# A change to a kernel

A Trainium2 kernel in Tile. Each change is traced through the code before it is run; then its result is given, and at the end why.

## The inputs

From the reference program:

~~~python
D_MODEL = 2048
BATCH = 1
SEQ = 256
DEPTH = 1
MIX_WIDTH = D_MODEL
DIFF_WIDTH = MIX_WIDTH // 2
MLA_WIDTH = MIX_WIDTH - DIFF_WIDTH
DIFF_HEAD_DIM = 64
DIFF_V_DIM = 2 * DIFF_HEAD_DIM
DIFF_HEADS = DIFF_WIDTH // DIFF_V_DIM
DIFF_ROT_DIM = DIFF_HEAD_DIM // 4
ROPE_THETA = 500000.0
LAMBDA_INIT_STD = 0.1
MLA_V_DIM = 128
MLA_HEADS = MLA_WIDTH // MLA_V_DIM
MLA_NOPE_DIM = 128
MLA_ROPE_DIM = 64
MLA_ROPE_THETA = 10000.0
Q_LORA_RANK = D_MODEL // 4
KV_LORA_RANK = D_MODEL // 8
D_FF = 4 * D_MODEL
Q_BLOCK = 128
NORM_EPS = 1e-6
N_MOD = 6
DIFF_Q_COLS = DIFF_HEADS * 2 * DIFF_HEAD_DIM
DIFF_K_COLS = DIFF_HEADS * 2 * DIFF_HEAD_DIM
DIFF_V_COLS = DIFF_HEADS * DIFF_V_DIM
IN_COLS = DIFF_Q_COLS + DIFF_K_COLS + DIFF_V_COLS + Q_LORA_RANK + KV_LORA_RANK + MLA_ROPE_DIM
FOX_HEADS = 8
FOX_HEAD_DIM = 128
FOX_WIDTH = FOX_HEADS * FOX_HEAD_DIM
NSA_HEADS = 8
NSA_KV_GROUPS = 2
NSA_HPG = NSA_HEADS // NSA_KV_GROUPS
NSA_QK_DIM = 192
NSA_V_DIM = 128
CMP_BLOCK = 32
def setup_inputs(seed=0):
    out = dict(first_inputs(seed))
    for name, value in second_inputs(seed + 1).items():
        if name != "x":
            out[name + "_2"] = value
    return out
def setup_inputs(seed=0):
    import zlib
    import numpy as np
    out = dict(_drawn_inputs(seed))
    spreads = {}
    factors = {'g_norm_mix': 8.0,
     'lambda_q1': 200.0,
     'lambda_k1': 64.0,
     'lambda_q2': 8.0,
     'lambda_k2': 8.0,
     'g_diff_sub': 6.597,
     'g_q_a': 8.0,
     'g_kv_a': 8.0,
     'g_norm_ffn': 3.283,
     'norm_attn_2': 5.527,
     'fox_f_bias_2': 64.0,
     'fox_q_gain_2': 8.0,
     'fox_k_gain_2': 8.0,
     'nsa_q_gain_2': 8.0,
     'nsa_kc_gain_2': 8.0,
     'nsa_ks_gain_2': 8.0,
     'nsa_kw_gain_2': 8.0,
     'cmp_pe_k_2': 8.0,
     'cmp_pe_v_2': 42.794,
     'norm_ffn_2': 4.033}
    for name, (base, spread) in spreads.items():
        noise = np.random.default_rng([zlib.crc32(name.encode()), seed]).standard_normal(out[name].shape)
        drawn = base * np.exp(spread * noise) if base else spread * noise
        out[name] = __import__('jax').numpy.asarray(drawn.astype(out[name].dtype))
    for name, factor in factors.items():
        out[name] = (out[name] * factor).astype(out[name].dtype)
    return out
~~~

## The kernel

This version passes the check below. Parts that the changes do not touch are left out, as marked.

~~~python
from contextlib import ExitStack
import numpy as np
import concourse.bass as bass
import concourse.tile as tile
from concourse import mybir
from concourse._compat import with_exitstack
F32 = mybir.dt.float32
F32R = mybir.dt.float32r
BF16 = mybir.dt.bfloat16
I32 = mybir.dt.int32
AF = mybir.ActivationFunctionType
OP = mybir.AluOpType
AX = mybir.AxisListType
P = 128
T = 256
D = 2048
# ... lines 17 to 19 left out
SPLIT_BUFS = 4
MORE_RAW = 2
# ... lines 22 to 27 left out
        self.hi, self.lo = hi, lo
    def __getitem__(self, idx):
        return HL(self.hi[idx], self.lo[idx])
class Kernel:
# ... lines 32 to 36 left out
        self.wraw = pool("wraw", RAW_BUFS)
        self.whl = pool("whl", SPLIT_BUFS)
        self.xp = pool("xp", 1)
        self.ap_ = pool("ap", 1)
# ... lines 41 to 48 left out
        self.done = set()
        self.now = 0
        self.budget = 2
        self.ahead = 2
    def acc(self):
        return self.ps_acc.tile([P, 512], F32, tag="acc", name="acc")
    def trp(self):
        return self.ps_tr.tile([P, 512], F32, tag="tr", name="tr")
    def att(self):
        return self.ps_at.tile([P, 512], F32, tag="at", name="at")
    def tiny(self, tag, n, dt=F32, bufs=None):
        return self.sm.tile([P, n], dt, tag=tag, name=tag, bufs=bufs)
    def s(self, name, lo=0, hi=None, rows=P):
        o, n = self.offs[name]
        return self.small[0:rows, o + lo:o + (n if hi is None else hi)]
# ... lines 64 to 74 left out
        for _ in range(3):
# ... lines 76 to 89 left out
    def mean_rsqrt(self, ss, n, count, tag, pool=False):
        ms = self.tiny("ms", n)
        self.nc.vector.tensor_scalar(ms, ss, 1.0 / count, EPS, op0=OP.mult, op1=OP.add)
        return self.rsqrt(ms, n, tag, pool)
    def split(self, dst, src, scale=None):
# ... lines 95 to 101 left out
    def hl_tile(self, pool, shape, tag, bufs=None):
        hi = pool.tile(shape, F32R, tag=tag + "h", name=tag + "h", bufs=bufs)
        lo = pool.tile(shape, F32R, tag=tag + "l", name=tag + "l", bufs=bufs)
        return HL(hi, lo)
    def mm3(self, out, x, w, start, stop):
        mm = self.nc.tensor.matmul
        mm(out, lhsT=x.hi, rhs=w.hi, start=start, stop=False)
        mm(out, lhsT=x.hi, rhs=w.lo, start=False, stop=False)
        mm(out, lhsT=x.lo, rhs=w.hi, start=False, stop=stop)
    def T(self, out, in_):
        n = in_.shape[0]
        self.nc.tensor.transpose(out, in_, self.ident[0:n, 0:n])
    def start_stream(self, plan):
        self.plan = plan
# ... lines 116 to 118 left out
        self.raw = {}
# ... lines 120 to 128 left out
            t = pool.tile([P, 1024], F32, tag="raw", name="raw")
# ... lines 130 to 133 left out
    def split_next(self):
        e = self.plan[self.split_ptr]
        nk, n = e["nk"], e["nk"] * e["w"]
        raw, pool = self.raw.pop(self.split_ptr)
        src = raw[:, :n]
        if e["kind"] != "w":
            self.ada_part(e, src)
        else:
            hi = self.whl.tile([P, 1024], F32R, tag="wh", name="wh")
            lo = self.whl.tile([P, 1024], F32R, tag="wl", name="wl")
# ... lines 144 to 149 left out
    def run_ada(self, q):
        while ("shift_m", q) not in self.done or ("scale_m", q) not in self.done:
            self.split_next()
    def split_ahead(self):
        while len(self.ready) < self.ahead and self.split_ptr < len(self.plan):
            self.split_next()
    def get(self):
        self.split_ahead()
        while self.plan[self.use_ptr]["kind"] != "w":
            self.use_ptr += 1
        self.use_ptr += 1
        return self.ready.pop(self.use_ptr - 1)
    def ada_part(self, e, src):
        v = self.nc.vector
# ... lines 164 to 184 stand in the diff
            self.ada_sum = self.tiny("ada_sum", 8)
# ... lines 186 to 200 stand in the diff
        return g
    def rows(self, cols, g, js=range(4)):
        for j in js:
            ps = self.trp()
            for i in range(4):
                kt = j * 4 + i
                self.nc.tensor.matmul(ps[:, i * P:(i + 1) * P],
                                      lhsT=cols[:, kt:kt + 1].to_broadcast([P, P]), rhs=self.ident,
                                      start=True, stop=True)
            self.nc.scalar.activation(g[:, j * 512:(j + 1) * 512], ps, AF.Copy)
    def add(self, gen, delay=1):
        f = [self.now + delay, gen]
        self.fillers.append(f)
        return f
# ... lines 215 to 219 left out
    def tick(self):
        self.now += 1
        self.step()
# ... lines 223 to 231 left out
    def ensure(self, *keys):
        for k in keys:
            start = self.now
            while k not in self.done:
                assert self.fillers and self.now < start + 1000, k
                if not self.step():
                    self.now += 1
# ... lines 239 to 242 left out
    def wait_for(self, *keys):
        while any(k not in self.done for k in keys):
            yield 1
    def linear(self, groups, w, evac, acc=None, first=True, last=True, needs={}):
        acc = acc or [self.acc(), self.acc()]
        n = len(groups)
        for g, xs in enumerate(groups):
# ... lines 250 to 261 left out
    def halves_of(self, X, kts):
        kts = list(kts)
        return [[X[:, kts[i]], X[:, kts[i + 1]]] for i in range(0, len(kts), 2)]
# ... lines 265 to 274 left out
        self.ones = self.const.tile([P, P], F32, name="ones")
# ... lines 276 to 278 left out
        self.mod = {k: self.const.tile([P, 16], F32, name=k)
                    for k in ("shift_m", "scale_m", "gate_m", "shift_f", "scale_f", "gate_f")}
        c = self.s("c")
        self.silu_row = self.adap.tile([P, D], F32, name="silu_row", bufs=1)
        self.silu_c = self.const.tile([P, 16], F32, name="silu_c")
# ... lines 284 to 286 left out
    def load_x(self):
        self.x = self.xp.tile([P, 2, D], F32, tag="x", name="x")
        for tt in range(2):
            self.nc.scalar.dma_start(self.x[:, tt], self.a["x"][0, tt * P:(tt + 1) * P, :])
    def rope_tables(self, pool):
# ... lines 292 to 298 left out
        for tt in range(2):
# ... lines 300 to 318 left out
        self.cos_m = self.const.tile([P, 2, 64], F32, name="cos_m")
        self.sin_m = self.const.tile([P, 2, 64], F32, name="sin_m")
# ... lines 321 to 327 left out
    def rope(self, x, cos, sin, slots, tmp):
# ... lines 329 to 337 left out
    def sumsq_chunk(self, src, ss):
        junk = self.junkp.tile([P, 512], F32, tag="junk", name="junk")
        self.nc.scalar.activation(junk[:, :src.shape[1]], src, AF.Square, accum_out=ss)
    def x_hat(self, kg, r, xh):
        for tt in range(2):
            self.nc.vector.tensor_scalar(xh[:, tt], self.x[:, tt, kg * 512:(kg + 1) * 512], r[:, tt:tt + 1], None,
                                         op0=OP.mult)
    def x_hat_T(self, b, xh):
        ps = self.trp()
        for i in range(2):
            for tt in range(2):
                self.T(ps[:, i * T + tt * P:i * T + (tt + 1) * P], xh[:, tt, (b * 2 + i) * P:(b * 2 + i + 1) * P])
        return ps.rearrange("p (i t) -> p i t", i=2)
    def modulate(self, A, kt, n, src, which, h):
        for i in range(n):
            k = kt + i
            self.nc.vector.tensor_scalar(h[:, i], src[:, i], self.mod["scale_" + which][:, k:k + 1],
                                         self.mod["shift_" + which][:, k:k + 1], op0=OP.mult, op1=OP.add)
        self.split(A[:, kt:kt + n], h)
    def new_A(self):
        return self.hl_tile(self.ap_, [P, 16, T], "A")
    def lam(self):
# ... lines 360 to 362 left out
        sq = self.tiny("lam_s", 2, bufs=1)
        for i in range(2):
            nc.vector.scalar_tensor_tensor(j, self.s("lam", i * 128, i * 128 + 64), 1.0,
                                           self.s("lam", i * 128 + 64, i * 128 + 128),
                                           op0=OP.mult, op1=OP.mult, accum_out=sq[:, i:i + 1])
        nc.scalar.activation(e, sq, AF.Exp)
        self.neglam = self.const.tile([P, 1], F32, name="neglam")
        nc.vector.tensor_sub(self.neglam, e[:, 1:2], e[:, 0:1])
# ... lines 371 to 549 stand in the diff
        yield 1
        ps = self.att()
        for tt in range(2):
            o = ps[:, tt * T:(tt + 1) * T]
            mm(o, lhsT=qn[:, h, tt * P:(tt + 1) * P], rhs=kn[:, h], start=True, stop=False)
            mm(o, lhsT=qr[:, h // 2, tt * P:(tt + 1) * P], rhs=kr[:, h % 2], start=False, stop=True)
        E = wp.tile([P, 512], F32, tag="E", name="E", bufs=4)
# ... lines 557 to 559 left out
        for tt in range(2):
# ... lines 561 to 564 left out
        r = self.tiny("r", 2)
        v.reciprocal(r, s)
        for tt in range(2):
            c = slice(tt * T, (tt + 1) * T)
            nc.scalar.activation(E[:, c], E[:, c], AF.Copy, scale=r[:, tt:tt + 1])
        yield 2
        PT = wp.tile([P, 512], F32, tag="PT", name="PT", bufs=3)
# ... lines 572 to 582 stand in the diff
        mm = nc.tensor.matmul
        tmp = wp.tile([P, 2, 4, 16], F32, tag="rt", name="rt", bufs=2)
        for tt in range(2):
            self.rope(pj[:, tt, 0:256].rearrange("p (s d) -> p s d", s=4)[:, :, 0:16],
                      self.cos_d[:, tt], self.sin_d[:, tt], 4, tmp)
        yield 2
        ps = self.trp()
# ... lines 590 to 600 left out
        for tt in range(2):
# ... lines 602 to 605 left out
        for tt in range(2):
            E = wp.tile([P, 2, T], F32, tag="E", name="E", bufs=4)
# ... lines 608 to 615 left out
        for tt in range(2):
# ... lines 617 to 625 left out
        po = self.att()
        ss = self.tiny("ssd", 2)
        for tt in range(2):
# ... lines 629 to 632 left out
        on = wp.tile([P, 2, P], F32, tag="on", name="on", bufs=2)
        for tt in range(2):
            nc.scalar.activation(on[:, tt], po[:, tt * P:(tt + 1) * P], AF.Copy, scale=r1[:, 2 * tt:2 * tt + 1])
        for tt in range(2):
            junk = wp.tile([P, P], F32, tag="jk", name="jk", bufs=1)
            nc.scalar.activation(junk, on[:, tt], AF.Square, accum_out=ss[:, tt:tt + 1])
        r = self.mean_rsqrt(ss, 2, 128, "r_d", True)
        yield 3
        for tt in range(2):
            nc.scalar.activation(on[:, tt], on[:, tt], AF.Copy, scale=r[:, tt:tt + 1])
        yield 1
        ps = self.trp()
        for tt in range(2):
            self.T(ps[:, tt * P:(tt + 1) * P], on[:, tt])
        nc.scalar.activation(O[:, h], ps[:, 0:T], AF.Copy, scale=self.g08)
# ... lines 648 to 693 stand in the diff
                c = slice(j * 512, (j + 1) * 512)
                v.tensor_mul(tmp, acc, gm[:, c])
# ... lines 696 to 711 stand in the diff
        es.close()
        return r
    def ffn1(self, r):
        nc, v = self.nc, self.nc.vector
        es = ExitStack()
        fp = es.enter_context(self.tc.tile_pool(name="ffn1", bufs=1))
        self.junkp = fp
        A = self.new_A()
        def prep():
            xhs = [fp.tile([P, 2, 512], F32, tag="m", name="xh", bufs=2) for kg in range(2)]
            self.x_hat(0, r, xhs[0])
            for kg in range(4):
                while ("scale_f", kg) not in self.done or ("shift_f", kg) not in self.done:
                    yield 1
                for b in range(2):
                    hh = fp.tile([P, 2, T], F32, tag="rl", name="hh", bufs=2)
                    ps = self.x_hat_T(b, xhs[kg])
                    if b == 0 and kg < 3:
                        if kg > 0:
                            xhs.append(fp.tile([P, 2, 512], F32, tag="m", name="xh", bufs=2))
# ... lines 732 to 736 left out
        allk = self.halves_of(A, range(16))
# ... lines 738 to 741 left out
        def ev1(c, m):
            def ev(acc, tt):
                if tt == 0:
                    m.append(fp.tile([P, 2, 512], F32, tag="m", name="m", bufs=2))
                    new_mid(c)
                rl = fp.tile([P, 512], F32, tag="rl", name="rl", bufs=2)
                nc.scalar.activation(rl, acc, AF.Relu)
                v.scalar_tensor_tensor(m[0][:, tt], acc, 0.0, rl, op0=OP.max, op1=OP.mult)
# ... lines 750 to 754 left out
        def ff1_start():
            accs = [[self.acc(), self.acc()], [self.acc(), self.acc()], [self.att(), self.att()]]
# ... lines 757 to 765 left out
        last = {}
        ss = self.tiny("ssl", 16, bufs=1)
        gf = fp.tile([P, D], F32, name="gfin")
        def ff2(b):
            self.ensure(("mid", 2 * b))
            groups = self.halves_of(mids[2 * b], range(4)) + self.halves_of(mids[2 * b + 1], range(4))
# ... lines 772 to 868 left out
        ss = self.tiny("ssh", 2 * n)
        for tt in range(2):
# ... lines 871 to 876 left out
        for tt in range(2):
# ... lines 878 to 898 left out
        ps = self.trp()
# ... lines 900 to 908 left out
        raw = self.junkp.tile([P, nt, 48], F32, tag="Fraw", name="Fraw", bufs=1)
# ... lines 910 to 929 left out
        acc = self.acc()
# ... lines 931 to 946 left out
        ps = self.trp()
# ... lines 948 to 952 left out
        po = self.att()[0:48, 0:n]
# ... lines 954 to 960 left out
        ss = self.tiny("ssc", 1, bufs=1)
        v.memset(ss, 1.0)
        nc.scalar.activation(kc, po, AF.Square, accum_out=ss[0:48])
        r = self.mean_rsqrt(ss, 1, 192, "r_c")
        nc.scalar.activation(kc, po, AF.Copy, scale=r[0:48])
        yield
        ps = self.trp()
# ... lines 968 to 996 left out
        sc = -float(192.0 ** -0.5)
# ... lines 998 to 1010 left out
    def nsa_head(self, h, qT, t, O, wp):
# ... lines 1012 to 1016 left out
        yield from self.wait_for(("nq", h // 2), "kc", "vc", "ks", "kw")
# ... lines 1018 to 1029 left out
        for tt in range(2):
# ... lines 1031 to 1033 left out
        E = wp.tile([P, 768], F32, tag="En", name="En", bufs=2)
# ... lines 1035 to 1037 left out
        ev = lambda tt, br: (E[:, br * P:(br + 1) * P] if tt == 0
                             else E[:, T + br * T:T + (br + 1) * T])
# ... lines 1040 to 1045 left out
        for tt in range(2):
# ... lines 1047 to 1054 left out
        for i, (tt, k) in enumerate(((0, 1), (0, 2), (1, 1), (1, 2), (0, 0), (1, 0))):
# ... lines 1056 to 1072 left out
        po = self.att()
# ... lines 1074 to 1080 left out
    def fox_head(self, h, pj, lf, ci, O, wp):
# ... lines 1082 to 1085 left out
        ps = self.att()
# ... lines 1087 to 1093 left out
        ps = self.trp()
# ... lines 1095 to 1102 left out
        ps = self.att()
        mm(ps[:, 0:T], lhsT=qT[:, P:T], rhs=kT, start=True, stop=True)
        mm(ps[:, T:384], lhsT=qT[:, 0:P], rhs=kT[:, 0:P], start=True, stop=True)
        E = wp.tile([P, 384], F32, tag="En", name="Ef", bufs=2)
# ... lines 1107 to 1122 left out
        po = self.att()
# ... lines 1124 to 1127 left out
    def block2(self, A):
        nc, v = self.nc, self.nc.vector
        es = ExitStack()
        bp = es.enter_context(self.tc.tile_pool(name="b2", bufs=1))
# ... lines 1132 to 1149 left out
        allk = self.halves_of(A, range(16))
        r12 = self.r12
        with ExitStack() as ec:
            cp = ec.enter_context(self.tc.tile_pool(name="cmp", bufs=1))
# ... lines 1154 to 1190 left out
                def ev(acc, tt):
                    nc.scalar.activation(pj[:, tt], acc, AF.Copy, scale=r12[:, tt:tt + 1])
# ... lines 1193 to 1208 left out
        wp = ea.enter_context(self.tc.tile_pool(name="wp2", bufs=1))
        self.junkp = wp
        O = self.hl_tile(bp, [P, 16, T], "O2")
# ... lines 1212 to 1217 left out
            def ev(acc, tt):
                nc.scalar.activation(pj[:, tt], acc, AF.Copy, scale=r12[:, tt:tt + 1])
# ... lines 1220 to 1234 left out
            def ev(acc, tt):
                nc.scalar.activation(pj[:, tt], acc, AF.Copy, scale=r12[:, tt:tt + 1])
# ... lines 1237 to 1240 left out
        held = self.linear(allk, 512, None)
# ... lines 1242 to 1268 left out
        ss = self.tiny("ss8", 8, bufs=2)
        self.junkp = mp
# ... lines 1271 to 1273 left out
            def ev(acc, tt):
                v.tensor_add(self.x[:, tt, c], acc, self.x[:, tt, c])
                self.sumsq_chunk(self.x[:, tt, c], ss[:, tt * 4 + j:tt * 4 + j + 1])
# ... lines 1277 to 1290 left out
    def ffn2(self, A, r):
        nc, v = self.nc, self.nc.vector
        es = ExitStack()
        fp = es.enter_context(self.tc.tile_pool(name="ffn2", bufs=1))
        allk = self.halves_of(A, range(16))
# ... lines 1296 to 1307 left out
        def down(cs, last):
            self.ensure(*[("mid2", c) for c in cs])
            groups = []
            for c in cs:
                groups += self.halves_of(mids.pop(c), range(4))
            for j in range(4):
                cc = slice(j * 512, (j + 1) * 512)
                def ev(acc, tt):
                    v.tensor_add(self.x[:, tt, cc], acc, self.x[:, tt, cc])
                    if last:
                        nc.scalar.dma_start(self.out[0, tt * P:(tt + 1) * P, cc], self.x[:, tt, cc])
# ... lines 1319 to 1328 left out
    def make_plan(self):
        a = self.a
        def tiles(name, nk, w, idx=None):
            ap = a[name]
            return [{"kind": "w", "ap": ap[i], "nk": nk, "w": w}
                    for i in (idx if idx is not None else range(ap.shape[0]))]
        def ada(sec, js=range(4)):
# ... lines 1336 to 1338 left out
        def mix(main, side, n_main, n_side):
            out = []
            while main or side:
                out += main[:n_main] + side[:n_side]
                main, side = main[n_main:], side[n_side:]
            return out
        def even(main, side):
            out, k = [], 0
            for i, t in enumerate(main):
                out.append(t)
                n = (i + 1) * len(side) // len(main)
                out += side[k:n]
                k = n
            return out
        cols = lambda name, c, n=8: tiles(name, 2, 512, range(c * n, (c + 1) * n))
        mod = lambda q: mix(ada("scale_m", [q]), ada("shift_m", [q]), 1, 1)
# ... lines 1355 to 1367 stand in the diff
            side += chunk(j)
# ... lines 1369 to 1375 stand in the diff
            for c in range(3):
                ff0 += tiles("ff1", 2, 512, (c * 8 + q * 2, c * 8 + q * 2 + 1))
        plan += even(ff0[:dlast], late) + ff0[dlast:]
        ff = cols("ff1", 3) + f2(0)
        for b in range(1, 7):
            ff += cols("ff1", 2 * b + 2) + f2(b) + cols("ff1", 2 * b + 3)
        ff += f2(7)
        plan += mix(ff, ada("gate_f"), 4, 1)
        plan += tiles("w2_kc", 2, 384) + tiles("w2_vc", 2, 288) + tiles("w2_ks", 2, 384)
# ... lines 1385 to 1398 left out
    def run(self, stop=None):
        with ExitStack() as es:
            self.adap = es.enter_context(self.tc.tile_pool(name="adap", bufs=2))
            with self.tc.tile_pool(name="wraw2", bufs=MORE_RAW) as more:
# ... lines 1403 to 1408 left out
            A = self.ffn1(r)
# ... lines 1410 to 1418 left out
def layout(inp):
    f = lambda n: np.asarray(inp[n])
    L = lambda n: f(n)[0]
    def pack(w, cols, kpg):
        K = w.shape[0]
        t = []
        for c in cols:
            b = w[:, c].reshape(K // (kpg * P), kpg, P, -1).transpose(0, 2, 1, 3)
            t.append(b.reshape(b.shape[0], P, -1))
        return np.ascontiguousarray(np.concatenate(t, 0))
    def chunks(n, w, start=0):
        return [np.arange(start + i * w, start + (i + 1) * w) for i in range(n)]
    cat = np.concatenate
    A = {}
    A["x"] = np.ascontiguousarray(f("x"))
    A["pos"] = np.ascontiguousarray(f("positions")[0].reshape(2, P).T)
# ... lines 1435 to 1441 stand in the diff
    b = L("b_ada")
    A["g_final_b"] = np.ascontiguousarray(np.broadcast_to(f("g_final"), (P, D)))
    wi = L("w_in")
    A["wi_q"] = pack(wi, [np.arange(3072, 3584)], 2)
    A["wi_kv"] = pack(wi, [np.arange(3584, 3904)], 2)
    A["wi_d"] = pack(wi, [cat([np.arange(s + h * P, s + (h + 1) * P) for s in (0, 1024, 2048)]) for h in range(8)], 2)
    wq = L("w_q_b")
    A["wq_n"] = pack(wq, [cat([np.arange(h * 192, h * 192 + 128) for h in range(s, s + 4)]) for s in (0, 4)], 2)
# ... lines 1450 to 1457 stand in the diff
        n = t.shape[0] // 4
        return np.ascontiguousarray(t.reshape(4, n, P, -1).transpose(1, 0, 2, 3).reshape(4 * n, P, -1))
    A["ff2"] = kmajor(L("w_ff2"))
    w2 = L("w_in_2")
    o = np.cumsum([0, 1024, 1024, 1024, 8, 1536, 384, 256, 384, 256, 384, 256, 24, 2048, 2048])
    fq, fk, fv, fl, nq, kc, vc, ks, vs, kw, vw, ng, ga, gb = (int(i) for i in o[:-1])
    A["w2_kc"] = pack(w2, [cat([np.arange(kc + s, kc + s + n) for s, n in ((0, 128), (192, 128), (128, 64), (320, 64))])], 2)
    A["w2_vc"] = pack(w2, [cat([np.arange(vc, vc + 256), np.arange(fl, fl + 8), np.arange(ng, ng + 24)])], 2)
# ... lines 1466 to 1486 left out
    def add(name, m):
        nonlocal n
        m = np.asarray(m)
        if m.shape[0] < P:
            m = cat([m, np.zeros((P - m.shape[0], m.shape[1]), m.dtype)], 0)
        S.append(m)
        offs[name] = (n, m.shape[1])
        n += m.shape[1]
# ... lines 1495 to 1535 left out
~~~

## The check

Each version is built for the chip and then run in the instruction-level simulator with its race detector on. The run must end, and the outputs must be finite and agree with the reference within bounds. A version can fail by a data race, a semaphore race, a deadlock, NaN or inf, wrong values, a read of memory that it has not written, or a refusal by the build. The simulator fills memory that was never written with NaN and refuses most reads of bytes that still belong to an earlier tile. Tile gives a tile its slot at its first write; tiles of one tag take their slots in the order in which the code first writes them, while other ready work may be reordered; a deadlock over slots is found when the kernel is built.

## Change 1, to the kernel above

~~~diff
--- before.py
+++ after.py
@@ -164,21 +164,15 @@
         sec, k = e["sec"], e["k"]
         if e["kind"] == "ada_pe":
             if k == 0:
-                self.ada_row = self.trp()
-            for kk in range(2):
-                kt = k * 2 + kk
-                self.nc.tensor.matmul(self.ada_row[0:1, :], lhsT=self.silu_c[:, kt:kt + 1],
-                                      rhs=src[:, kk * 512:(kk + 1) * 512], start=kt == 0, stop=kt == 15)
+                self.ada_col = self.tiny("ada_col", 8)
+            ps = self.trp()
+            for kk in range(8):
+                kt = (k % 2) * 8 + kk
+                self.nc.tensor.matmul(ps[:, 0:1], lhsT=src[:, kk * P:(kk + 1) * P],
+                                      rhs=self.silu_c[:, kt:kt + 1], start=kk == 0, stop=kk == 7)
+            self.nc.scalar.activation(self.ada_col[:, k:k + 1], ps[:, 0:1], AF.Copy)
             if k == 7:
-                row = self.junkp.tile([P, 512], F32, tag="junk", name="row")[0:1]
-                self.nc.scalar.activation(row, self.ada_row[0:1, :], AF.Copy)
-                ps = self.trp()
-                for i in range(4):
-                    self.nc.tensor.matmul(ps[:, i:i + 1], lhsT=row[:, i * P:(i + 1) * P], rhs=self.ones[0:1, 0:1],
-                                          start=True, stop=True)
-                c = slice(e["j"] * 4, e["j"] * 4 + 4)
-                v.tensor_add(self.mod[sec][:, c], ps[:, 0:4], self.s("b_" + sec)[:, c])
-                self.done.add((sec, e["j"]))
+                self.ada_end(e, self.ada_col)
             return
         junk = self.adap.tile([P, 1024], BF16, tag="ajunk", name="ajunk", bufs=1)
         if k == 0:
@@ -186,15 +180,19 @@
         v.scalar_tensor_tensor(junk, src, 1.0, self.silu_row[:, (k % 2) * 1024:(k % 2 + 1) * 1024],
                                op0=OP.mult, op1=OP.mult, accum_out=self.ada_sum[:, k:k + 1])
         if k == 7:
-            c = slice(e["j"] * 4, e["j"] * 4 + 4)
-            dst = self.mod[sec][:, c]
-            h = self.ada_sum.rearrange("p (i h) -> p i h", h=2)
-            v.tensor_add(dst, h[:, :, 0], h[:, :, 1])
-            v.tensor_add(dst, dst, self.s("b_" + sec)[:, c])
-            if sec.startswith("scale"):
-                gain = self.s("g_norm_mix" if sec == "scale_m" else "g_norm_ffn")[:, c]
-                v.scalar_tensor_tensor(dst, dst, 1.0, gain, op0=OP.add, op1=OP.mult)
-            self.done.add((sec, e["j"]))
+            self.ada_end(e, self.ada_sum)
+    def ada_end(self, e, sums):
+        v = self.nc.vector
+        sec = e["sec"]
+        c = slice(e["j"] * 4, e["j"] * 4 + 4)
+        dst = self.mod[sec][:, c]
+        h = sums.rearrange("p (i h) -> p i h", h=2)
+        v.tensor_add(dst, h[:, :, 0], h[:, :, 1])
+        v.tensor_add(dst, dst, self.s("b_" + sec)[:, c])
+        if sec.startswith("scale"):
+            gain = self.s("g_norm_mix" if sec == "scale_m" else "g_norm_ffn")[:, c]
+            v.scalar_tensor_tensor(dst, dst, 1.0, gain, op0=OP.add, op1=OP.mult)
+        self.done.add((sec, e["j"]))
     def row_of(self, sec, pool):
         g = pool.tile([P, D], F32, name=sec)
         self.rows(self.mod[sec], g)
@@ -371,179 +369,213 @@
         nc.vector.tensor_scalar(self.neglam, self.neglam, -0.2, None, op0=OP.add)
         self.g08 = self.const.tile([P, 1], F32, name="g08")
         nc.vector.tensor_scalar(self.g08, self.s("g_diff_sub"), 1.0 - 0.2, None, op0=OP.mult)
-    def block1_attention_proj(self):
+    def block1_attention(self):
         nc, v = self.nc, self.nc.vector
         es = ExitStack()
-        keep = es.enter_context(self.tc.tile_pool(name="mla", bufs=1))
-        qn = keep.tile([P, 8, T], F32, name="qn")
-        kn = keep.tile([P, 8, T], F32, name="kn")
-        vm = keep.tile([P, 2, 1024], F32, name="vm")
-        qr = keep.tile([P, 4, T], F32, name="qr")
-        kr = keep.tile([P, 2, T], F32, name="kr")
-        v.memset(kr, 0.0)
-        pj0 = keep.tile([P, 2, 384], F32, name="pj0")
-        pj1 = keep.tile([P, 2, 384], F32, name="pj1")
+        wp = es.enter_context(self.tc.tile_pool(name="wp1", bufs=1))
+        self.junkp = wp
+        kabs = []
+        for i in range(2):
+            k = wp.tile([P, 2, T], F32, name=f"kab{i}")
+            v.memset(k, 0.0)
+            kabs.append(k)
         sc = -float(192.0 ** -0.5)
-        with ExitStack() as e2:
-            tp = e2.enter_context(self.tc.tile_pool(name="lat", bufs=1))
-            self.junkp = tp
-            lat = {}
-            def ql_():
-                if "ql" not in lat:
-                    lat["ql"] = tp.tile([P, 2, 512], F32, tag="ql", name="ql")
-                return lat["ql"]
-            kv = tp.tile([P, 2, 384], F32, name="kv")
-            cq = self.hl_tile(tp, [P, 4, T], "cq")
-            ckv = self.hl_tile(tp, [P, 2, T], "ckv")
-            ssq = self.tiny("ssq", 2, bufs=1)
-            ssk = self.tiny("ssk", 2, bufs=1)
-            def ev_q(acc, tt):
-                nc.scalar.activation(ql_()[:, tt], acc, AF.Copy)
-                self.sumsq_chunk(acc, ssq[:, tt:tt + 1])
-            def cq_gen():
-                yield
-                r = self.mean_rsqrt(ssq, 2, 512, "r_q")
-                ql = lat["ql"]
-                for tt in range(2):
-                    v.tensor_scalar(ql[:, tt], ql[:, tt], r[:, tt:tt + 1], None, op0=OP.mult)
-                yield
-                for b in range(2):
-                    ps = self.trp()
-                    for i in range(2):
-                        for tt in range(2):
-                            self.T(ps[:, i * T + tt * P:i * T + (tt + 1) * P],
-                                   ql[:, tt, (b * 2 + i) * P:(b * 2 + i + 1) * P])
-                    for i in range(2):
-                        kt = b * 2 + i
-                        self.split(cq[:, kt], ps[:, i * T:(i + 1) * T], self.s("g_q_a", kt, kt + 1))
-                self.done.add("cq")
-            def ev_kv(acc, tt):
-                nc.scalar.activation(kv[:, tt, 0:320], acc, AF.Copy)
-                self.sumsq_chunk(acc[:, 0:256], ssk[:, tt:tt + 1])
-            def ckv_gen():
-                yield
-                r = self.mean_rsqrt(ssk, 2, 256, "r_k")
-                tmp = tp.tile([P, 2, 1, 64], F32, name="kr_tmp")
-                for tt in range(2):
-                    v.tensor_scalar(kv[:, tt, 0:256], kv[:, tt, 0:256], r[:, tt:tt + 1], None, op0=OP.mult)
-                    self.rope(kv[:, tt, None, 256:320], self.cos_m[:, tt], self.sin_m[:, tt], 1, tmp)
-                    v.tensor_copy(kv[:, tt, 320:384], kv[:, tt, 256:320])
-                yield 3
+        e2 = ExitStack()
+        tp = e2.enter_context(self.tc.tile_pool(name="lat", bufs=1))
+        cq = self.hl_tile(tp, [P, 4, T], "cq")
+        ckv = self.hl_tile(tp, [P, 2, T], "ckv")
+        pjs = [tp.tile([P, 2, 384], F32, name=f"pj{i}") for i in range(8)]
+        kv = tp.tile([P, 2, 384], F32, name="kv")
+        lat = {}
+        ssq = self.tiny("ssq", 2, bufs=1)
+        ssk = self.tiny("ssk", 2, bufs=1)
+        def ev_q(acc, tt):
+            if "ql" not in lat:
+                lat["ql"] = tp.tile([P, 2, 512], F32, tag="ql", name="ql")
+            nc.scalar.activation(lat["ql"][:, tt], acc, AF.Copy)
+            self.sumsq_chunk(acc, ssq[:, tt:tt + 1])
+        def cq_gen():
+            yield
+            r = self.mean_rsqrt(ssq, 2, 512, "r_q")
+            ql = lat["ql"]
+            for tt in range(2):
+                v.tensor_scalar(ql[:, tt], ql[:, tt], r[:, tt:tt + 1], None, op0=OP.mult)
+            yield
+            for b in range(2):
                 ps = self.trp()
                 for i in range(2):
                     for tt in range(2):
-                        self.T(ps[:, i * T + tt * P:i * T + (tt + 1) * P], kv[:, tt, i * P:(i + 1) * P])
-                for kt in range(2):
-                    self.split(ckv[:, kt], ps[:, kt * T:(kt + 1) * T], self.s("g_kv_a", kt, kt + 1))
-                ps = self.trp()
+                        self.T(ps[:, i * T + tt * P:i * T + (tt + 1) * P],
+                               ql[:, tt, (b * 2 + i) * P:(b * 2 + i + 1) * P])
+                for i in range(2):
+                    kt = b * 2 + i
+                    self.split(cq[:, kt], ps[:, i * T:(i + 1) * T], self.s("g_q_a", kt, kt + 1))
+                yield 1
+            self.done.add("cq")
+        def part(dst, w, q):
+            def ev(acc, tt):
+                if q == 0:
+                    nc.scalar.activation(dst[:, tt, 0:w], acc, AF.Copy)
+                else:
+                    v.tensor_add(dst[:, tt, 0:w], acc, dst[:, tt, 0:w])
+                if q == 3 and dst is kv:
+                    self.sumsq_chunk(kv[:, tt, 0:256], ssk[:, tt:tt + 1])
+            return ev
+        def ckv_gen():
+            yield
+            r = self.mean_rsqrt(ssk, 2, 256, "r_k")
+            tmp = tp.tile([P, 2, 1, 64], F32, name="kr_tmp")
+            for tt in range(2):
+                v.tensor_scalar(kv[:, tt, 0:256], kv[:, tt, 0:256], r[:, tt:tt + 1], None, op0=OP.mult)
+                self.rope(kv[:, tt, None, 256:320], self.cos_m[:, tt], self.sin_m[:, tt], 1, tmp)
+                v.tensor_copy(kv[:, tt, 320:384], kv[:, tt, 256:320])
+            yield 3
+            ps = self.trp()
+            for i in range(2):
                 for tt in range(2):
-                    self.T(ps[:, tt * P:(tt + 1) * P], kv[:, tt, 256:384])
-                v.tensor_copy(kr[0:64, 0], ps[0:64, 0:T])
-                v.tensor_copy(kr[64:128, 1], ps[64:128, 0:T])
-                self.done.add("ckv")
+                    self.T(ps[:, i * T + tt * P:i * T + (tt + 1) * P], kv[:, tt, i * P:(i + 1) * P])
+            for kt in range(2):
+                self.split(ckv[:, kt], ps[:, kt * T:(kt + 1) * T], self.s("g_kv_a", kt, kt + 1))
+            self.done.add("ckv")
+        for _ in range(6):
+            self.split_next()
+        self.lam()
+        self.rope_tables(tp)
+        for _ in range(8):
+            self.split_next()
+        ss = self.tiny("ss8", 8, bufs=2)
+        for tt in range(2):
+            for j in range(4):
+                self.sumsq_chunk(self.x[:, tt, j * 512:(j + 1) * 512], ss[:, tt * 4 + j:tt * 4 + j + 1])
+        s2 = self.tiny("ssx", 2)
+        v.tensor_reduce(s2, ss.rearrange("p (t j) -> p t j", t=2), axis=AX.X, op=OP.add)
+        r = self.mean_rsqrt(s2, 2, D, "r_mix")
+        A = self.new_A()
+        def next_x(q):
+            xh = tp.tile([P, 2, 512], F32, tag="ql", name="xh")
+            hh = tp.tile([P, 4, T], F32, tag="rtmp", name="hh")
+            self.x_hat(q, r, xh)
+            for b in range(2):
+                nc.scalar.activation(hh[:, 2 * b:2 * b + 2], self.x_hat_T(b, xh), AF.Copy)
+            return hh
+        def make_h(q, hh):
+            self.run_ada(q)
+            for b in (0, 2):
+                self.modulate(A, 4 * q + b, 2, hh[:, b:b + 2], "m", hh[:, b:b + 2])
+        accq = [self.acc(), self.acc()]
+        pairs = [[self.acc(), self.acc()], [self.att(), self.att()]]
+        self.ahead = 3
+        make_h(0, next_x(0))
+        self.split_ahead()
+        for q in range(4):
+            xs = self.halves_of(A, range(q * 4, q * 4 + 4))
+            self.linear(xs, 512, ev_q, acc=accq, first=q == 0, last=q == 3)
+            if q < 3:
+                hh = next_x(q + 1)
+            else:
+                self.add(cq_gen())
+                O = self.xp.tile([P, 16, T], F32, tag="x", name="O")
+            for i in range(7):
+                acc = pairs[i % 2] if q < 3 else None
+                if i == 0:
+                    self.linear(xs, 320, part(kv, 320, q), acc=acc)
+                    if q == 3:
+                        self.add(ckv_gen())
+                    continue
+                h = i - 1
+                self.linear(xs, 384, part(pjs[h], 384, q), acc=acc)
+                if q == 3:
+                    self.add(self.diff_head(h, pjs[h], O, wp, kabs[h % 2]))
+                elif i == 5:
+                    make_h(q + 1, hh)
+        self.ahead = SPLIT_BUFS
+        allk = self.halves_of(A, range(16))
+        for h in (6, 7):
+            pj = pjs[h]
             def ev_d(acc, tt):
-                nc.scalar.activation(pj0[:, tt], acc, AF.Copy)
-            for _ in range(6):
-                self.split_next()
-            self.lam()
-            self.rope_tables(tp)
-            for _ in range(8):
-                self.split_next()
-            ss = self.tiny("ss8", 8, bufs=2)
-            for tt in range(2):
-                for j in range(4):
-                    self.sumsq_chunk(self.x[:, tt, j * 512:(j + 1) * 512], ss[:, tt * 4 + j:tt * 4 + j + 1])
-            s2 = self.tiny("ssx", 2)
-            v.tensor_reduce(s2, ss.rearrange("p (t j) -> p t j", t=2), axis=AX.X, op=OP.add)
-            r = self.mean_rsqrt(s2, 2, D, "r_mix")
-            A = self.new_A()
-            jobs = [([self.acc(), self.acc()], 512, ev_q, cq_gen), ([self.acc(), self.acc()], 320, ev_kv, ckv_gen),
-                    ([self.att(), self.att()], 384, ev_d, None)]
-            def next_x(q):
-                xh = tp.tile([P, 2, 512], F32, tag="ql", name="xh")
-                hh = tp.tile([P, 4, T], F32, tag="rtmp", name="hh")
-                self.x_hat(q, r, xh)
-                for b in range(2):
-                    nc.scalar.activation(hh[:, 2 * b:2 * b + 2], self.x_hat_T(b, xh), AF.Copy)
-                return hh
-            hh = next_x(0)
-            for q in range(4):
-                self.ahead = (3, 3, 3, 3)[q]
-                self.run_ada(q)
-                if q in (0,):
-                    self.split_ahead()
-                for b in (0, 2):
-                    self.modulate(A, 4 * q + b, 2, hh[:, b:b + 2], "m", hh[:, b:b + 2])
-                for i, (acc, w, ev, gen) in enumerate(jobs):
-                    self.linear(self.halves_of(A, range(q * 4, q * 4 + 4)), w, ev, acc=acc, first=q == 0, last=q == 3)
-                    if q == 3 and gen:
-                        self.add(gen())
-                    if i == 0 and q < 3:
-                        hh = next_x(q + 1)
-            self.ahead = SPLIT_BUFS
-            def ev_d1(acc, tt):
-                nc.scalar.activation(pj1[:, tt], acc, AF.Copy)
-            self.linear(self.halves_of(A, range(16)), 384, ev_d1)
-            self.ensure("cq")
-            for half in range(2):
-                acc = [self.acc(), self.acc()]
-                Ws = [self.get(), self.get()]
-                for h4 in range(4):
-                    o = acc[h4 // 2][:, (h4 % 2) * T:(h4 % 2 + 1) * T]
-                    for kt in range(4):
-                        self.mm3(o, Ws[kt // 2][:, kt % 2, h4 * P:(h4 + 1) * P], cq[:, kt], kt == 0, kt == 3)
-                for b in range(2):
+                nc.scalar.activation(pj[:, tt], acc, AF.Copy)
+            self.linear(allk, 384, ev_d)
+            self.add(self.diff_head(h, pj, O, wp, kabs[h % 2]))
+        X, Y = [self.ap_.tile([P, 16, T], F32, tag=t, name=t + "m") for t in ("Ah", "Al")]
+        qn, kn = X[:, 0:8], X[:, 8:16]
+        vm = Y[:, 0:8].rearrange("p (a b) t -> p a (b t)", a=2)
+        qr, kr = Y[:, 8:12], Y[:, 12:14]
+        mla = (qn, kn, vm, qr, kr)
+        self.ensure("cq")
+        self.ahead = 3
+        for half in range(2):
+            acc = [self.acc(), self.acc()]
+            Ws = [self.get(), self.get()]
+            for h4 in range(4):
+                o = acc[h4 // 2][:, (h4 % 2) * T:(h4 % 2 + 1) * T]
+                for kt in range(4):
+                    self.mm3(o, Ws[kt // 2][:, kt % 2, h4 * P:(h4 + 1) * P], cq[:, kt], kt == 0, kt == 3)
+                if h4 % 2:
+                    b = h4 // 2
                     nc.scalar.activation(qn[:, half * 4 + b * 2:half * 4 + b * 2 + 2],
                                          acc[b].rearrange("p (h t) -> p h t", h=2), AF.Copy, scale=sc)
-                self.tick()
-                self.tick()
-            qrt = tp.tile([P, 2, 512], F32, tag="ql", name="qrt")
-            rtmp = tp.tile([P, 2, 8, 64], F32, tag="rtmp", name="rtmp")
-            def ev_qr(acc, tt):
-                nc.scalar.activation(qrt[:, tt], acc, AF.Copy)
-                self.rope(qrt[:, tt].rearrange("p (h d) -> p h d", h=8), self.cos_m[:, tt], self.sin_m[:, tt],
-                          8, rtmp)
-            self.linear(self.halves_of(cq, range(4)), 512, ev_qr)
-            def qr_gen():
-                yield
-                for b in range(2):
-                    ps = self.trp()
-                    for i in range(2):
-                        for tt in range(2):
-                            self.T(ps[:, i * T + tt * P:i * T + (tt + 1) * P],
-                                   qrt[:, tt, (b * 2 + i) * P:(b * 2 + i + 1) * P])
-                    nc.scalar.activation(qr[:, b * 2:b * 2 + 2], ps.rearrange("p (i t) -> p i t", i=2),
-                                         AF.Copy, scale=sc)
-                self.done.add("qr")
-            self.add(qr_gen())
-            self.ensure("ckv")
-            for half in range(2):
-                acc = [self.acc(), self.acc()]
-                Ws = [self.get(), self.get()]
-                for h4 in range(4):
-                    o = acc[h4 // 2][:, (h4 % 2) * T:(h4 % 2 + 1) * T]
-                    for kt in range(2):
-                        self.mm3(o, Ws[kt][:, 0, h4 * P:(h4 + 1) * P], ckv[:, kt], kt == 0, kt == 1)
-                for b in range(2):
+                    self.tick()
+        qrt = tp.tile([P, 2, 512], F32, tag="ql", name="qrt")
+        rtmp = tp.tile([P, 2, 8, 64], F32, tag="rtmp", name="rtmp")
+        def ev_qr(acc, tt):
+            nc.scalar.activation(qrt[:, tt], acc, AF.Copy)
+            self.rope(qrt[:, tt].rearrange("p (h d) -> p h d", h=8), self.cos_m[:, tt], self.sin_m[:, tt],
+                      8, rtmp)
+        self.linear(self.halves_of(cq, range(4)), 512, ev_qr)
+        def qr_gen():
+            v.memset(kr, 0.0)
+            yield
+            ps = self.trp()
+            for tt in range(2):
+                self.T(ps[:, tt * P:(tt + 1) * P], kv[:, tt, 256:384])
+            v.tensor_copy(kr[0:64, 0], ps[0:64, 0:T])
+            v.tensor_copy(kr[64:128, 1], ps[64:128, 0:T])
+            yield 1
+            for b in range(2):
+                ps = self.trp()
+                for i in range(2):
+                    for tt in range(2):
+                        self.T(ps[:, i * T + tt * P:i * T + (tt + 1) * P],
+                               qrt[:, tt, (b * 2 + i) * P:(b * 2 + i + 1) * P])
+                nc.scalar.activation(qr[:, b * 2:b * 2 + 2], ps.rearrange("p (i t) -> p i t", i=2),
+                                     AF.Copy, scale=sc)
+            self.done.add("qr")
+        self.ensure("ckv")
+        self.add(qr_gen(), 2)
+        OT = {}
+        for half in range(2):
+            acc = [self.acc(), self.acc()]
+            Ws = [self.get(), self.get()]
+            for h4 in range(4):
+                o = acc[h4 // 2][:, (h4 % 2) * T:(h4 % 2 + 1) * T]
+                for kt in range(2):
+                    self.mm3(o, Ws[kt][:, 0, h4 * P:(h4 + 1) * P], ckv[:, kt], kt == 0, kt == 1)
+                if h4 % 2:
+                    b = h4 // 2
                     nc.scalar.activation(kn[:, half * 4 + b * 2:half * 4 + b * 2 + 2],
                                          acc[b].rearrange("p (h t) -> p h t", h=2), AF.Copy)
-                acc = [self.acc(), self.acc()]
-                for tt in range(2):
-                    for kt in range(2):
-                        self.mm3(acc[tt], ckv[:, kt, tt * P:(tt + 1) * P], Ws[kt][:, 0, 512:1024], kt == 0, kt == 1)
-                    nc.scalar.activation(vm[:, tt, half * 512:(half + 1) * 512], acc[tt], AF.Copy)
+                    self.tick()
+            acc = [self.acc(), self.acc()]
+            for tt in range(2):
+                for kt in range(2):
+                    self.mm3(acc[tt], ckv[:, kt, tt * P:(tt + 1) * P], Ws[kt][:, 0, 512:1024], kt == 0, kt == 1)
+                nc.scalar.activation(vm[:, tt, half * 512:(half + 1) * 512], acc[tt], AF.Copy)
                 self.tick()
-                self.tick()
-            self.ensure("qr")
-            self.drain_local = True
-        return es, (qn, kn, vm, qr, kr), A, (pj0, pj1)
+            if half == 0:
+                self.ensure("qr")
+            for h in range(half * 4, half * 4 + 4):
+                self.add(self.mla_head(h, mla, OT, wp), 1 + h % 4)
+        self.ahead = SPLIT_BUFS
+        self.ensure(*[("diff", h) for h in range(8)])
+        e2.close()
+        return es, O, OT, wp
     def p_transpose_evac(self, blocks, dst, n):
         ps = self.trp()
         rows = blocks[0][1].shape[1]
         for o, b in blocks:
             self.T(ps[0:rows, o:o + b.shape[0]], b)
         self.nc.scalar.activation(dst, ps[0:rows, 0:n], AF.Copy)
-    def mla_head(self, h, t, O, wp):
+    def mla_head(self, h, t, OT, wp):
         nc, v = self.nc, self.nc.vector
         qn, kn, vm, qr, kr = t
         mm = nc.tensor.matmul
@@ -572,11 +604,12 @@
         self.p_transpose_evac([(kt * T + tt * P, E[:, tt * T + kt * P:tt * T + (kt + 1) * P])
                                for kt in range(2) for tt in range(2)], PT, 512)
         yield 2
+        yield from self.wait_for("OT")
         po = self.att()
         for kt in range(2):
             mm(po[:, 0:T], lhsT=vm[:, kt, h * P:(h + 1) * P], rhs=PT[:, kt * T:(kt + 1) * T],
                start=kt == 0, stop=kt == 1)
-        nc.scalar.activation(O[:, 8 + h], po[:, 0:T], AF.Copy)
+        self.split(OT["OT"][:, 8 + h], po[:, 0:T])
         self.done.add(("mla", h))
     def diff_head(self, h, pj, O, wp, kab):
         nc, v = self.nc, self.nc.vector
@@ -648,46 +681,22 @@
         self.done.add(("diff", h))
     def block1(self):
         nc, v = self.nc, self.nc.vector
-        es, mla, A, pj01 = self.block1_attention_proj()
-        O = self.xp.tile([P, 16, T], F32, tag="x", name="O")
-        wp = es.enter_context(self.tc.tile_pool(name="wp1", bufs=1))
-        kabs = []
-        for i in range(2):
-            k = wp.tile([P, 2, T], F32, name=f"kab{i}")
-            v.memset(k, 0.0)
-            kabs.append(k)
-        allk = self.halves_of(A, range(16))
-        pjs = list(pj01) + [wp.tile([P, 2, 384], F32, name=f"pj{i}") for i in (2, 3)]
-        for h in range(8):
-            self.add(self.mla_head(h, mla, O, wp), 4)
-            pj = pjs[h % 4]
-            if h < 2:
-                self.add(self.diff_head(h, pj, O, wp, kabs[h]))
-                continue
-            if h >= 4:
-                self.ensure(("diff", h - 4))
-            def ev(acc, tt):
-                nc.scalar.activation(pj[:, tt], acc, AF.Copy)
-            self.linear(allk, 384, ev)
-            self.add(self.diff_head(h, pj, O, wp, kabs[h % 2]))
-        OT = self.new_A()
-        self.ensure(*[("mla", h) for h in range(8)])
-        for i in range(8, 16, 2):
+        es, O, where, wp = self.block1_attention()
+        op = es.enter_context(self.tc.tile_pool(name="outp", bufs=1))
+        OT = self.hl_tile(op, [P, 16, T], "OT")
+        where["OT"] = OT
+        self.done.add("OT")
+        for i in range(0, 8, 2):
             self.split(OT[:, i:i + 2], O[:, i:i + 2])
-        self.ensure(*[("diff", h) for h in range(4)])
-        for i in range(0, 4, 2):
-            self.split(OT[:, i:i + 2], O[:, i:i + 2])
-        gm = wp.tile([P, D], F32, name="gm")
+        self.load_x()
+        gm = op.tile([P, D], F32, name="gm")
         def gm_gen():
             for j in range(4):
                 self.rows(self.mod["gate_m"], gm, [j])
                 self.done.add(("gm", j))
                 yield 1
-        self.add(gm_gen())
         ss = self.tiny("ss8", 8, bufs=2)
-        order = [list(range(8, 12)), list(range(12, 16)), list(range(0, 4)), list(range(4, 8))]
-        pre = self.halves_of(OT, order[0] + order[1] + order[2])
-        post = self.halves_of(OT, order[3])
+        groups = self.halves_of(OT, range(16))
         def ev(j):
             def f(acc, tt):
                 tmp = wp.tile([P, 512], F32, tag="E", name="gtmp", bufs=4)
@@ -696,16 +705,17 @@
                 v.tensor_add(self.x[:, tt, c], self.x[:, tt, c], tmp)
                 self.sumsq_chunk(self.x[:, tt, c], ss[:, tt * 4 + j:tt * 4 + j + 1])
             return f
-        accs = [self.linear(pre, 512, None, last=False) for j in range(2)]
+        accs = [self.linear(groups[0:4], 512, None, last=False) for j in range(2)]
+        self.add(gm_gen())
+        self.ensure(*[("mla", h) for h in range(4)])
+        for j in range(2):
+            self.linear(groups[4:6], 512, None, acc=accs[j], first=False, last=False)
         self.drain()
-        self.split(OT[:, 4:8], O[:, 4:8])
-        self.load_x()
-        self.junkp = wp
         for j in range(2):
-            self.linear(post, 512, ev(j), acc=accs[j], first=False)
+            self.linear(groups[6:8], 512, ev(j), acc=accs[j], first=False)
         for j in range(2, 4):
             self.raw_pools = self.raw_pools[:1]
-            self.linear(pre + post, 512, ev(j))
+            self.linear(groups, 512, ev(j))
         s2 = self.tiny("ssx", 2)
         v.tensor_reduce(s2, ss.rearrange("p (t j) -> p t j", t=2), axis=AX.X, op=OP.add)
         r = self.mean_rsqrt(s2, 2, D, "r_ffn")
@@ -1355,13 +1365,17 @@
         plan = mod(0)
         for q in range(4):
             two = (2 * q, 2 * q + 1)
-            part = tiles("wi_q", 2, 512, two) + tiles("wi_kv", 2, 320, two) + tiles("wi_d", 2, 384, two)
-            plan += mix(part, mod(q + 1) if q < 3 else [], 1, 3)
-        first = (tiles("wi_d", 2, 384, range(8, 16)) + tiles("wq_n", 2, 512) + tiles("wq_r", 2, 512)
-                 + tiles("wkv", 1, 1024) + tiles("wi_d", 2, 384, range(16, 64)))
+            part = tiles("wi_q", 2, 512, two) + tiles("wi_kv", 2, 320, two)
+            for h in range(6):
+                part += tiles("wi_d", 2, 384, [h * 8 + i for i in two])
+            plan += even(part[:13], mod(q + 1) if q < 3 else []) + part[13:]
+        first = (tiles("wi_d", 2, 384, range(48, 64)) + tiles("wq_n", 2, 512) + tiles("wq_r", 2, 512)
+                 + tiles("wkv", 1, 1024))
         wo = lambda j, lo, hi: tiles("wo", 2, 512, range(j * 8 + lo, j * 8 + hi))
-        first += wo(0, 0, 6) + wo(1, 0, 6) + wo(0, 6, 8) + wo(1, 6, 8) + wo(2, 0, 8) + wo(3, 0, 8)
-        n1, n2, dfr, dlast = 24, 48, 1, 14
+        for lo, hi in ((0, 4), (4, 6), (6, 8)):
+            first += wo(0, lo, hi) + wo(1, lo, hi)
+        first += wo(2, 0, 8) + wo(3, 0, 8)
+        dfr, dlast = 1, 14
         side = ada("gate_m")
         chunk = lambda j: ada("scale_f", [j]) + ada("shift_f", [j])
         for j in range(4 - dfr):
@@ -1369,7 +1383,7 @@
         late = []
         for j in range(4 - dfr, 4):
             late += chunk(j)
-        plan += even(first[:28], side[:n1]) + even(first[28:76], side[n1:n1 + n2]) + even(first[76:], side[n1 + n2:])
+        plan += even(first, side)
         f2 = lambda b: tiles("ff2", 2, 512, [(b * 4 + k) * 4 + j for j in range(4) for k in range(4)])
         ff0 = []
         for q in range(4):
@@ -1435,7 +1449,8 @@
     wa = L("w_ada")
     for i, k in enumerate(("shift_m", "scale_m", "gate_m", "shift_f", "scale_f", "gate_f")):
         if k == "shift_m":
-            A["ada_" + k] = pack(wa, chunks(4, 512), 2)
+            w = wa[:, i * D:(i + 1) * D].reshape(2, 8, P, 16, P).transpose(3, 0, 2, 1, 4)
+            A["ada_" + k] = np.ascontiguousarray(w).reshape(32, P, 1024)
         else:
             w = wa[:, i * D:(i + 1) * D].reshape(2, 1024, 16, P).transpose(2, 0, 3, 1)
             A["ada_" + k] = np.ascontiguousarray(w).reshape(32, P, 1024)
@@ -1450,8 +1465,7 @@
     A["wq_r"] = pack(wq, [cat([np.arange(h * 192 + 128, h * 192 + 192) for h in range(8)])], 2)
     A["wkv"] = pack(L("w_kv_b"), [cat([np.arange(h * 256 + o, h * 256 + o + 128) for o in (0, 128)
                                        for h in range(s, s + 4)]) for s in (0, 4)], 1)
-    rows = cat([np.arange(k * 512, (k + 1) * 512) for k in (2, 3, 0, 1)])
-    A["wo"] = pack(L("w_out")[rows], chunks(4, 512), 2)
+    A["wo"] = pack(L("w_out"), chunks(4, 512), 2)
     A["ff1"] = pack(L("w_ff1"), chunks(16, 512), 2)
     def kmajor(w):
         t = pack(w, chunks(4, 512), 2)
~~~

### Trace

1. Hunks in order.
- `ada_part`: the shift_m path drops one `trp()` row held over eight entries. It now takes one `trp()` bank per entry and collects into a new tiny tile `ada_col` [128, 8].
- `ada_end`: the old tail, made shared by both paths.
- `block1_attention`: pool `wp1` opens first, `lat` is nested in it. Eight `pjs`, `kv` and `pjs` 0..5 built from partial sums, q/k/v/rope tiles moved onto tags Ah/Al as `X`, `Y`.
- `mla_head`: waits for "OT", then splits from PSUM into OT.
- `block1`: new pool `outp` (OT, gm), output projection in natural order.
- `make_plan`: new weight order. `layout`: shift_m and wo repacked.

2. Does the shift_m packing match the matmul? `reshape(2, 8, P, 16, P).transpose(3, 0, 2, 1, 4)` gives axes (column block, half, row in block, kt, column), so tile t has column block t//2 and half t%2. Entry k of chunk j, taken as tile 8j+k (the body of `ada` is left out), is column block 4j+k//2. At k=0, `kt` runs 0..7; at k=5, 8..15; at k=7, 8..15 of block 4j+3. `lhsT=src[:, kk*P:(kk+1)*P]` is [128 rows, 128 columns] and rhs is `silu_c[:, kt]`, so the output partition is the column. `ada_end` folds "(i h)" with h=2: i=k//2, h=k%2. Numbers agree with `self.mod[sec][:, 4j+i]`.

3. PSUM state there: one group of eight, `start=kk == 0`, into column 0 of its own bank. The Trainium skill's PSUM page says the first matmul clears has_written bits over its bank and quadrants; no other group lives in that tile. ACT then reads PSUM and writes SBUF, which is legal. `ada_col` is first allocated at k=0 and all eight columns are written before `ada_end` reads them. scale_m entries alternate but use `ada_sum`.

4. Weight order for q. `part` is 2 wi_q, 2 wi_kv, 12 wi_d = 16 tiles, and the code consumes 512, 320, then h=0..5, two groups each: the same order. `even(part[:13], mod(q+1))` puts all 16 ada entries by part[12]. `make_h(q + 1, hh)` runs at i=5, after 14 tiles are taken; with `ahead = 3` the take of part[13] already split part[15]. `run_ada` therefore finds its keys done and cannot overfill `whl`. At q=3 the side is empty, and `even` yields n=0.

5. Partial sums: q=0 copies, q=1..3 `v.tensor_add(dst, acc, dst)`. One PSUM and one SBUF input, inside the VectorE rule. Each `linear` here has first=True, so bank reuse through `pairs` starts afresh; the overwriting matmul depends on the evacuation by tile tracking. `accq` alone spans q with first=q==0, and no other group uses its banks. At q=3 `acc=None` takes new tiles once `pairs[0]` or `accq` is evacuated; both evacuations precede or do not depend on the new ones. kv's square sum reads 0:256 only at q==3, complete by then.

6. Tag "ql": xh for q=0..3, then lat["ql"] at q=3, then qrt. Each is first written after the earlier one's last reader is emitted (`x_hat_T` for xh, `cq_gen` before `ensure("cq")` for ql). Tag "rtmp": hh of q+1 is written after `modulate` of q; rtmp comes after hh of q=3. Both close.

7. Is O taking x's slot too early? `O = self.xp.tile(...)` follows `next_x(3)`, so every reader of the first x is emitted. The second `load_x` follows the split of O[:, 0:8], and mla heads no longer write O. The `ensure` over all eight diff heads before `e2.close()` covers O's writers and the pjs readers.

8. X and Y on Ah/Al: same 16 KiB each. A's last readers are the two `linear(allk, 384, ev_d)`, emitted before the first `qn` write. vm is Y[:, 0:8] as 2 x 1024, qr 8..11, kr 12..13: disjoint. `v.memset(kr, 0.0)` precedes the two half copies, and kv 256:384 still lives in lat. "qr" is ensured before any mla head is added; heads 4..7 are added after kn and vm half 1. `self.drain()` precedes ffn1's `new_A`.

9. Could mla heads waiting on "OT" lock up PT (3 slots) and the trp banks? Heads 0..3 join with delays 1..4; half 1 gives four ticks, budget 2, then only leftover diff steps run before `self.done.add("OT")`. A head needs at least yields 1 and 2 before PT. A fourth PT written before "OT" would wait for head 0's PV matmul, which itself comes only after "OT", and could close a cycle. The bank counts and `step` are left out; the printed ticks leave few heads that far along. No cycle is shown.

10. kabs shared by h%2 while heads now join every two-group linear instead of every eight-group one. Would head 2 overwrite kab0 before head 0's scores are emitted? The write and read lines, and the filler choice, are left out. Heads 0 and 2 are still two linears apart and join in order, so the older one leads; an overtaking would need queue delay beyond that gap. It stays a risk, not a finding.

11. Later weights: wi_d 48..63 (16), wq_n 4, wq_r 2, wkv 4, then wo(0..1) by 4, 2, 2, then wo(2), wo(3). Consumption: groups[0:4], [4:6], [6:8] for j=0,1, then all eight groups. They agree. `Ws` pairs with ahead 3 hold two plus two ready, four slots. Natural rows of w_out match: the old order put rows 1024.. with OT 8.., the new keeps that pairing.

12. Is gate_m written before `gm_gen` reads it? first has 26+32=58 tiles; side has 32+48=80. Gate_m's 32 entries are passed by main tile 24 (24*80//58=33); `self.add(gm_gen())` comes after 34. gm's four chunks are drained before the first `ev`. scale_f/shift_f chunks 0..2 finish within `first`, chunk 3 in `late`.

13. `split(OT["OT"][:, 8 + h], po[:, 0:T])` reads PSUM without a scale; the body of `split` is left out, though cq already splits from PSUM and modulate already omits the scale. PV now waits until OT exists. OT halves 8..11 are read after `ensure` of mla 0..3, halves 12..15 after the drain.

14. Space: lat sheds nothing large but gains 24 KiB of pjs beside wp, while the 36 KiB `mla` pool goes. The later phase swaps that pool and 6 KiB of pj for OT's 32 KiB. Growth is small and the total cannot be formed from printed lines.

15. Weighing: index maps, plan order and slot lifetimes all agree. The riskiest new access is X/Y over A's slots, closed by the last `self.linear(allk, 384, ev_d)` standing before the first qn write. Remaining doubt is kab sharing, the PT wait and space, all resting on omitted lines. The forecast is that the version passes.

Verdict before the run: it passes the check (chance of passing: 70 in 100).

### Result

The version passed the check.

## Why change 1 passed

A near version deadlocked:

~~~text
DeadlockException: Deadlock detected!
Tile wh_3662 (needed by I-3664, InstActivation from kernel.py::96) is waiting for a slot of tag 'wh' (without tag= or offset=, a tile's tag is its name) of pool 'whl' (bufs=4); all of that tag's slots are held by wh_3485, wh_3521, wh_3531, wh_3652.
Tile raw_3666 (needed by I-3667, InstDMACopy from kernel.py::131) is waiting for a slot of tag 'raw' (without tag= or offset=, a tile's tag is its name) of pool 'wraw' (bufs=6); all of that tag's slots are held by raw_3519, raw_3525, raw_3529, raw_3535, raw_3656, raw_3660.
If the tiles on a line above must be live at the same time, raise bufs= for their tag or give some of them another tag.
[cut]
~~~

From that version to this one:

~~~diff
--- before.py
+++ after.py
@@ -503,4 +503,5 @@
         mla = (qn, kn, vm, qr, kr)
         self.ensure("cq")
+        self.ahead = 3
         for half in range(2):
             acc = [self.acc(), self.acc()]
@@ -565,4 +566,5 @@
             for h in range(half * 4, half * 4 + 4):
                 self.add(self.mla_head(h, mla, OT, wp), 1 + h % 4)
+        self.ahead = SPLIT_BUFS
         self.ensure(*[("diff", h) for h in range(8)])
         e2.close()
~~~

The tightest place is the paired fetch `Ws = [self.get(), self.get()]`. By the code, `get` calls `split_ahead`, which splits until `self.ahead` weights are ready, and only then pops one.

With `self.ahead = 3`, the first `get` leaves two ready. The second splits one more, so one popped plus three ready weights are live: four, exactly `SPLIT_BUFS`. Every split is then placed without needing a slot whose readers are not yet written.

With `ahead` still at 4, the second `get` asks for a fifth `wh` tile while the first of the pair is unread; its `mm3` readers come later in the code. The message fits: `whl` has bufs=4, held by wh_3485, wh_3521, wh_3531, wh_3652, and wh_3662 waits. Likely wh_3485 is the popped weight and wh_3652 and wh_3662 are the two splits of one pair. `raw` is also full, at six, likely behind that split.

The near version lacks only the `self.ahead = 3` before these loops and the `self.ahead = SPLIT_BUFS` that restores it after them. The old kernel also ran such pairs at `SPLIT_BUFS` and passed, so a fifth request alone is not always fatal. There both evacuations followed all four `h4` rounds; the new code puts the first of them and a `self.tick()` after the second round, so that two rounds which still read the pair come after both. Which edge closes the cycle is not printed.

The trace in hindsight. Step 11 decided it: "with ahead 3 hold two plus two ready, four slots" recounts correctly, after peaking at one popped plus three ready. It treated this in a line and did not ask what `ahead` 4 would do. Step 15 ranked the X/Y slots riskiest instead, so the real risk was only partly reached. Step 9's "only leftover diff steps run" rests on the left-out `step`: `ensure` steps whatever fillers it picks. Steps 10 and 14 also rested on left-out lines. The pass settles the PT wait and the space, by the build, and the kab sharing, for the simulator; it is no proof of the run on the chip.

To carry over. Where code fetches two prefetched weights before using either, count popped plus ready tiles against the pool's bufs at the second fetch. When evacuations or fillers move between their uses, recheck a look-ahead that needed one slot more than the pool has.
